# A change to a kernel

A Trainium2 kernel in Tile for eight cores. Each change is traced through the code before it is run; then its result is given, and at the end why.

## The reference

~~~python
import math
import jax, jax.numpy as jnp
from jax import lax
import numpy as np
D_MODEL = 1024
BATCH = 1
SEQ = 2048
DEPTH = 1
MIX_WIDTH = D_MODEL
GLA_WIDTH = MIX_WIDTH // 2
GLA_HEADS = 4
GLA_DV = GLA_WIDTH // GLA_HEADS
GLA_DK = GLA_DV // 2
GLA_KEY_WIDTH = GLA_HEADS * GLA_DK
GATE_RANK = 16
GATE_TAU = 16.0
CHUNK = 64
FNET_WIDTH = MIX_WIDTH - GLA_WIDTH
FNET_GROUPS = 4
FNET_GDIM = FNET_WIDTH // FNET_GROUPS
LN_EPS = 1e-5
RMS_EPS = 1e-6
DEEPNORM_ALPHA = (2.0 * DEPTH) ** 0.25
DEEPNORM_BETA = (8.0 * DEPTH) ** -0.25
_SPLITS = [GLA_KEY_WIDTH,
           GLA_KEY_WIDTH,
           GLA_WIDTH,
           GATE_RANK,
           GATE_RANK,
           GLA_WIDTH,
           FNET_WIDTH,
           FNET_WIDTH]
IN_WIDTH = sum(_SPLITS)
_OFFSETS = list(np.cumsum(_SPLITS)[:-1])
kernel_name = "hybrid_gla_fnet_deepnorm_encoder"
def _gla_chunked(q, k, v, log_a):
    B, S, H, DK = q.shape
    DV = v.shape[-1]
    n = S // CHUNK
    def to_chunks(t):
        return t.reshape(B, n, CHUNK, H, t.shape[-1]).transpose(1, 0, 3, 2, 4)
    qc, kc, vc, gc = (to_chunks(t) for t in (q, k, v, log_a))
    bc = jnp.cumsum(gc, axis=3)
    mask = jnp.tril(jnp.ones((CHUNK, CHUNK), dtype=bool))[:, :, None]
    def step(state, inp):
        qi, ki, vi, bi = inp
        b_last = bi[:, :, -1:, :]
        diff = bi[:, :, :, None, :] - bi[:, :, None, :, :]
        decay = jnp.exp(jnp.where(mask, diff, -jnp.inf))
        scores = jnp.einsum('bhid,bhjd,bhijd->bhij', qi, ki, decay)
        o = (jnp.einsum('bhij,bhjv->bhiv', scores, vi)
             + jnp.einsum('bhid,bhdv->bhiv', qi * jnp.exp(bi), state))
        k_dec = ki * jnp.exp(b_last - bi)
        state = (jnp.exp(b_last)[:, :, 0, :, None] * state
                 + jnp.einsum('bhjd,bhjv->bhdv', k_dec, vi))
        return state, o
    state0 = jnp.zeros((B, H, DK, DV), jnp.float32)
    _, o = lax.scan(step, state0, (qc, kc, vc, bc))
    return o.transpose(1, 0, 3, 2, 4).reshape(B, S, H, DV)
def _layernorm(x, g, b):
    xf = x.astype(jnp.float32)
    mu = jnp.mean(xf, axis=-1, keepdims=True)
    var = jnp.mean(jnp.square(xf - mu), axis=-1, keepdims=True)
    y = (xf - mu) * lax.rsqrt(var + LN_EPS) * g.astype(jnp.float32) + b.astype(jnp.float32)
    return y.astype(x.dtype)
def setup_float32(seed: int = 0) -> dict:
    key = jax.random.key(0)
    ks = jax.random.split(key, 12)
    x = jax.random.normal(ks[0], (BATCH, SEQ, D_MODEL), jnp.float32)
    w_in = jax.random.normal(ks[1], (DEPTH, D_MODEL, IN_WIDTH), jnp.float32) * D_MODEL ** -0.5
    v0, v1 = 2 * GLA_KEY_WIDTH, 2 * GLA_KEY_WIDTH + GLA_WIDTH
    w_in = w_in.at[:, :, v0:v1].multiply(DEEPNORM_BETA)
    w_gate_up_fwd = jax.random.normal(ks[2], (DEPTH, GATE_RANK, GLA_KEY_WIDTH), jnp.float32) * GATE_RANK ** -0.5
    b_gate_fwd = jax.random.normal(ks[3], (DEPTH, GLA_KEY_WIDTH), jnp.float32) * 0.1
    w_gate_up_bwd = jax.random.normal(ks[4], (DEPTH, GATE_RANK, GLA_KEY_WIDTH), jnp.float32) * GATE_RANK ** -0.5
    b_gate_bwd = jax.random.normal(ks[5], (DEPTH, GLA_KEY_WIDTH), jnp.float32) * 0.1
    gla_norm_g = 1.0 + 0.02 * jax.random.normal(ks[6], (DEPTH, GLA_WIDTH), jnp.float32)
    w_fnet = jax.random.normal(ks[7], (DEPTH, FNET_GROUPS, FNET_GDIM, FNET_GDIM), jnp.float32) * FNET_GDIM ** -0.5
    w_out = jax.random.normal(ks[8], (DEPTH, MIX_WIDTH, D_MODEL), jnp.float32) * (MIX_WIDTH ** -0.5 * DEEPNORM_BETA)
    ln_g = 1.0 + 0.02 * jax.random.normal(ks[9], (DEPTH, D_MODEL), jnp.float32)
    ln_b = 0.02 * jax.random.normal(ks[10], (DEPTH, D_MODEL), jnp.float32)
    return {"x": x, "w_in": w_in, "w_gate_up_fwd": w_gate_up_fwd, "b_gate_fwd": b_gate_fwd,
            "w_gate_up_bwd": w_gate_up_bwd, "b_gate_bwd": b_gate_bwd, "gla_norm_g": gla_norm_g,
            "w_fnet": w_fnet, "w_out": w_out, "ln_g": ln_g, "ln_b": ln_b}
def reference_float32(x, w_in, w_gate_up_fwd, b_gate_fwd, w_gate_up_bwd, b_gate_bwd, gla_norm_g,
              w_fnet, w_out, ln_g, ln_b):
    B, S, _ = x.shape
    f32 = jnp.float32
    for l in range(DEPTH):
        proj = jnp.einsum('bsd,de->bse', x, w_in[l])
        q, k, v, gf_lr, gb_lr, z_gla, u, z_fnet = jnp.split(proj, _OFFSETS, axis=-1)
        qh = (q.astype(f32) * (GLA_DK ** -0.5)).reshape(B, S, GLA_HEADS, GLA_DK)
        kh = k.astype(f32).reshape(B, S, GLA_HEADS, GLA_DK)
        vh = v.astype(f32).reshape(B, S, GLA_HEADS, GLA_DV)
        log_af = jax.nn.log_sigmoid(
            jnp.einsum('bsr,rk->bsk', gf_lr.astype(f32), w_gate_up_fwd[l].astype(f32))
            + b_gate_fwd[l].astype(f32)) / GATE_TAU
        log_ab = jax.nn.log_sigmoid(
            jnp.einsum('bsr,rk->bsk', gb_lr.astype(f32), w_gate_up_bwd[l].astype(f32))
            + b_gate_bwd[l].astype(f32)) / GATE_TAU
        log_af = log_af.reshape(B, S, GLA_HEADS, GLA_DK)
        log_ab = log_ab.reshape(B, S, GLA_HEADS, GLA_DK)
        o_fwd = _gla_chunked(qh, kh, vh, log_af)
        flip = lambda t: jnp.flip(t, axis=1)
        o_bwd = flip(_gla_chunked(flip(qh), flip(kh), flip(vh), flip(log_ab)))
        o = o_fwd + o_bwd
        o = o * lax.rsqrt(jnp.mean(jnp.square(o), axis=-1, keepdims=True) + RMS_EPS)
        o = o.reshape(B, S, GLA_WIDTH) * gla_norm_g[l].astype(f32)
        y_gla = o * jax.nn.silu(z_gla.astype(f32))
        ug = u.astype(f32).reshape(B, S, FNET_GROUPS, FNET_GDIM)
        uf = jnp.fft.fft2(ug, axes=(1, 3), norm='ortho').real.astype(f32)
        uf = jnp.einsum('bsgc,gcd->bsgd', uf, w_fnet[l].astype(f32)).reshape(B, S, FNET_WIDTH)
        y_fnet = uf * jax.nn.silu(z_fnet.astype(f32))
        mix = jnp.concatenate([y_gla, y_fnet], axis=-1).astype(x.dtype)
        y = jnp.einsum('bse,ed->bsd', mix, w_out[l])
        x = _layernorm(DEEPNORM_ALPHA * x + y, ln_g[l], ln_b[l])
    return x
_drawn_inputs = setup_float32
def setup_float32(seed=0):
    import zlib
    import numpy as np
    out = dict(_drawn_inputs(seed))
    spreads = {}
    factors = {'w_gate_up_fwd': 4.062,
     'b_gate_fwd': 8.0,
     'w_gate_up_bwd': 3.977,
     'b_gate_bwd': 8.0,
     'gla_norm_g': 8.0,
     'ln_g': 2.85,
     'ln_b': 2.921}
    for name, (base, spread) in spreads.items():
        noise = np.random.default_rng([zlib.crc32(name.encode()), seed]).standard_normal(out[name].shape)
        drawn = base * np.exp(spread * noise) if base else spread * noise
        out[name] = __import__('jax').numpy.asarray(drawn.astype(out[name].dtype))
    for name, factor in factors.items():
        out[name] = (out[name] * factor).astype(out[name].dtype)
    return out
def setup_inputs():
    return {k: jnp.asarray(v).astype(jnp.bfloat16) for k, v in setup_float32(0).items()}
def reference(**inputs):
    out = reference_float32(**{k: v.astype(jnp.float32) for k, v in inputs.items()})
    return jax.tree.map(lambda v: v.astype(jnp.bfloat16), out)
~~~

## The kernel

This version passes the check below.

~~~python
import numpy as np
import ml_dtypes
import concourse.bass as bass
from concourse import mybir
from concourse.replica_groups import get_cc_xor_peer_info
BF = mybir.dt.bfloat16
F32 = mybir.dt.float32
AF = mybir.ActivationFunctionType
ALU = mybir.AluOpType
NPBF = ml_dtypes.bfloat16
S, D = 2048, 1024
GROUPS = [list(range(8))]
ALPHA = 2.0 ** 0.25
KN = 129
def input_shard_spec():
    return {}
def _shared_consts():
    r = np.arange(128)
    i_ = np.eye(128)
    s, t = r[:, None], r[None, :]
    f = -1.0 / 16.0
    parts = {
        "I": i_,
        "ON": np.full((128, 1), f),
        "TF": np.concatenate([(s <= t) * 1.0 - (s <= 63), (s <= t) * 1.0, (s > t) * 1.0], 1) * f,
        "TB": np.concatenate([(s >= t) * 1.0 - (s >= 64), (s >= t) * 1.0, (s < t) * 1.0], 1) * f,
        "MF": (s < t) * 1.0 + 2.0 * (s == t),
        "MB": (s > t) * 1.0,
        "CC": np.cos(2 * np.pi * s * t / 128),
        "SC": np.sin(2 * np.pi * s * t / 128),
        "O1": np.full((128, 128), 1.0 / 128),
    }
    off, o = {}, 0
    for k, v in parts.items():
        off[k] = o
        o += v.shape[1]
    return np.concatenate(list(parts.values()), 1).astype(NPBF), off
def _core_tables():
    n = np.arange(1024) + 0.5
    tabs = []
    for c in range(8):
        k = np.arange(KN) + 128 * c
        th = 2 * np.pi * n[:, None] * k[None, :] / S
        cs = np.cos(th).reshape(8, 128, KN).transpose(1, 0, 2)
        sn = np.sin(th).reshape(8, 128, KN).transpose(1, 0, 2)
        ko = np.concatenate([k[0:128], k[128:0:-1]])
        al = np.cos(np.pi * ko / S)[None].repeat(128, 0) / ALPHA
        be = np.sin(np.pi * ko / S)[None].repeat(128, 0) / ALPHA
        tabs.append(np.concatenate([cs.reshape(128, -1), sn.reshape(128, -1), al, be], 1))
    return np.stack(tabs).astype(NPBF)
def kernel(tc, ins, outs):
    nc = tc.nc
    x, w_in, w_out = ins["x"], ins["w_in"], ins["w_out"]
    out = outs[0]
    cst_np, co = _shared_consts()
    ctab_np = _core_tables()
    cst_d = nc.inline_tensor(cst_np, name="cst_tab")
    ctab_d = nc.inline_tensor(ctab_np, name="core_tab")
    pid = nc.sync.partition_id()
    NCST = cst_np.shape[1]
    NTAB = ctab_np.shape[2]
    PE, ACT, DVE, POOL = (getattr(mybir.EngineType, n) for n in ("PE", "Activation", "DVE", "Pool"))
    with tc.sbuf_pool(name="sb", bufs=1) as sb, tc.psum_pool(name="pp", bufs=8) as pp, tc.manual_schedule(engines={PE, ACT, DVE}):
        def ps(shape, dtype=F32):
            return pp.tile(shape, dtype, tag="ps", name="ps")
        def T(shape, dtype=BF, name=None):
            return sb.tile(shape, dtype, name=name)
        ident = T([128, 128], name="ident")
        cst = T([128, NCST], name="cst")
        xab = T([128, 2, D], name="xab")
        wvg = T([128, 8, 544], name="wvg")
        wbig = T([128, 4, 8, 512], name="wbig")
        wqk, wu, wzg, wzf = (wbig[:, i] for i in range(4))
        wo = T([128, 8, D], name="wo")
        w2 = T([33, 512], name="w2")
        wf = T([128, 512], name="wf")
        tab = T([128, NTAB], name="tab")
        lng = T([128, D], name="lng")
        lnb = T([128, D], name="lnb")
        gg = T([128, 4], name="gg")
        def win(c0, c1, a0=0, a1=8):
            return w_in[0, a0 * 128:a1 * 128, c0:c1].rearrange("(a p) c -> p a c", p=128)
        warm = T([128, 512], name="warm")
        nc.vector.memset(warm[:], 0.0)
        nc.vector.memset(w2[:], 0.0)
        nc.scalar.dma_start(out=ident[:], in_=cst_d[:, 0:128])
        nc.scalar.dma_start(out=wvg[:, 0:2], in_=win(512, 1056, 0, 2))
        nc.scalar.dma_start(out=w2[0:16, 0:256], in_=ins["w_gate_up_fwd"][0, :, :])
        nc.scalar.dma_start(out=w2[16:32, 256:512], in_=ins["w_gate_up_bwd"][0, :, :])
        nc.scalar.dma_start(out=w2[32:33, 0:256], in_=ins["b_gate_fwd"][0:1, :])
        nc.scalar.dma_start(out=w2[32:33, 256:512], in_=ins["b_gate_bwd"][0:1, :])
        nc.sync.dma_start(out=xab[:, 0, :], in_=x[0, bass.ds(pid * 128, 128), :])
        nc.sync.dma_start(out=xab[:, 1, :], in_=x[0, bass.ds(pid * (-128) + 1920, 128), :])
        nc.sync.dma_start(out=wvg[:, 2:5], in_=win(512, 1056, 2, 5))
        nc.sync.dma_start(out=wvg[:, 5:8], in_=win(512, 1056, 5, 8))
        nc.sync.dma_start(out=wqk[:, :, 256:512], in_=win(256, 512))
        nc.sync.dma_start(out=cst[:], in_=cst_d[:, :])
        nc.sync.dma_start(out=wu, in_=win(1568, 2080))
        nc.sync.dma_start(out=wqk[:, :, 0:256], in_=win(0, 256))
        nc.sync.dma_start(out=wzg, in_=win(1056, 1568))
        nc.sync.dma_start(out=wzf, in_=win(2080, 2592))
        def load_after(prod, dst, src):
            ld = nc.sync.dma_start(out=dst, in_=src)
            tc.add_manual_dep(ld.ins, prod.ins.name, mybir.DependencyInfo(mybir.DependencyClass.Sync, mybir.DependencyReason.DATA), reason="load")
        def C(name, lo=0, n=128):
            return cst[:, co[name] + lo: co[name] + lo + n]
        eps_r = T([128, 1], F32, name="eps_r")
        eps_l = T([128, 1], F32, name="eps_l")
        nc.vector.memset(eps_r[:], 1e-6)
        nc.vector.memset(eps_l[:], 1e-5 / ALPHA ** 2)
        gT = T([33, 256], name="gT")
        nc.vector.memset(gT[32:33, :], 1.0)
        nc.scalar.preload_act_table_set("natural_log_exp_and_others")
        mm = nc.tensor.matmul
        pw = ps([128, 512])
        def keep_warm(k, n=512):
            for _ in range(k):
                mm(pw[:, 0:n], lhsT=warm[:, 0:128], rhs=warm[:, 0:n], start=True, stop=True)
        keep_warm(10)
        xT = T([128, 8, 256], name="xT")
        for t in range(2):
            p = ps([128, 8, 128], BF)
            for d in range(8):
                nc.tensor.transpose(p[:, d, :], xab[:, t, d * 128:(d + 1) * 128], ident[:])
            if t == 0:
                nc.vector.tensor_copy(xT[:, :, 0:128], p[:])
            else:
                nc.scalar.copy(xT[:, :, 128:256], p[:])
        xTr = T([128, 8, 128], name="xTr")
        nc.gpsimd.tensor_copy(xTr[:], xT[:, :, 255:127:-1])
        keep_warm(4)
        pg = ps([32, 256])
        pv = [ps([128, 512]) for _ in range(2)]
        L, v = [None, None], [None, None]
        def decay():
            p, y = [], []
            for t in range(2):
                p.append(ps([128, 512]))
                mm(p[t][:], lhsT=gT[:, t * 128:(t + 1) * 128], rhs=w2[:], start=True, stop=True)
            for t in range(2):
                y.append(sb.tile([128, 512], F32, name="gy", tag="f512", bufs=2))
                nc.vector.tensor_scalar(y[t][:], p[t][:], -40.0, None, op0=ALU.max)
                nc.scalar.activation(y[t][:], y[t][:], AF.Exp, scale=-1.0)
                nc.scalar.activation(y[t][:], y[t][:], AF.Ln, bias=1.0)
            for t in range(2):
                L[t] = T([128, 512], name=f"L{t}")
                nc.vector.scalar_tensor_tensor(L[t][:], p[t][:], -1.0, y[t][:], op0=ALU.mult, op1=ALU.max)
        def vpart(t, d0, d1):
            for d in range(d0, d1):
                mm(pv[t][:], lhsT=xT[:, d, t * 128:(t + 1) * 128], rhs=wvg[:, d, 0:512], start=d == 0, stop=d == 7)
        for d0, d1 in ((0, 2), (2, 5), (5, 8)):
            for d in range(d0, d1):
                mm(pg[:], lhsT=wvg[:, d, 512:544], rhs=xT[:, d, :], start=d == 0, stop=d == 7)
            if d1 == 8:
                nc.vector.tensor_copy(gT[0:32, :], pg[:])
            vpart(0, d0, d1)
            if d1 < 8:
                vpart(1, d0, d1)
        decay()
        vpart(1, 5, 8)
        for t in range(2):
            v[t] = T([128, 512], name=f"v{t}")
            nc.scalar.copy(v[t][:], pv[t][:])
        def projT(w, c0):
            p = ps([128, 2, 256])
            for j in range(2):
                for d in range(8):
                    mm(p[:, j, :], lhsT=w[:, d, c0 + j * 128:c0 + (j + 1) * 128], rhs=xT[:, d, :], start=d == 0, stop=d == 7)
            return p
        qT = T([128, 2, 2, 128], name="qT")
        kT = T([128, 2, 2, 128], name="kT")
        p = projT(wqk, 256)
        nc.vector.tensor_copy(kT[:].rearrange("p a t i -> p a (t i)"), p[:])
        send = T([128, 8, 2, 66], name="send")
        s5 = send[:].rearrange("p (e h) s f -> p e h s f", h=2)
        ens, kds = [], []
        for t in range(2):
            p = ps([128, 512])
            mm(p[:, 0:256], lhsT=C("TF", 256), rhs=L[t][:, 0:256], start=True, stop=True)
            mm(p[:, 256:512], lhsT=C("TB", 256), rhs=L[t][:, 256:512], start=True, stop=True)
            en = sb.tile([128, 2, 256], BF, name="en", tag="en", bufs=2)
            nc.scalar.activation(en[:].rearrange("p a b -> p (a b)"), p[:], AF.Exp)
            ens.append(en)
        pt = ps([128, 4, 2])
        for dr in range(2):
            for a in range(2):
                for t in range(2):
                    s = t if dr == 0 else 1 - t
                    mm(pt[:, dr * 2 + a, s:s + 1], lhsT=L[t][:, dr * 256 + a * 128:dr * 256 + (a + 1) * 128],
                       rhs=C("ON", 0, 1), start=True, stop=True)
        dec = T([128, 4, 2], F32, name="dec")
        nc.scalar.activation(dec[:], pt[:], AF.Exp)
        for vh in range(2):
            nc.vector.tensor_copy(s5[:, :, vh, :, 64], dec[:])
            nc.vector.tensor_tensor(s5[:, :, vh, :, 65], dec[:], s5[:, :, vh, :, 64], op=ALU.subtract)
        pk = ps([128, 2, 2, 128], BF)
        for t in range(2):
            for a in range(2):
                nc.tensor.transpose(pk[:, t, a, :], kT[:, a, t, :], ident[:])
        for t in range(2):
            kd = sb.tile([128, 2, 256], BF, name="kd", tag="kd", bufs=2)
            nc.vector.tensor_tensor(kd[:], pk[:, t].rearrange("p a i -> p (a i)").unsqueeze(1).broadcast_to([128, 2, 256]), ens[t][:], op=ALU.mult)
            kds.append(kd)
        pA = ps([128, 512])
        for d in range(6):
            mm(pA[:], lhsT=xT[:, d, 0:128], rhs=wu[:, d, :], start=d == 0, stop=False)
        for t in range(2):
            p = ps([128, 2, 4, 64])
            for dr in range(2):
                for h in range(4):
                    r0 = 64 * (h % 2)
                    mm(p[r0:r0 + 64, dr, 2 * (h // 2):2 * (h // 2) + 2, :].rearrange("p a f -> p (a f)"), lhsT=kds[t][:, dr, h * 64:(h + 1) * 64],
                       rhs=v[t][:, h * 128:(h + 1) * 128], start=True, stop=True)
            nc.vector.tensor_copy(send[:, 0:4, t, 0:64], p[:, 0])
            last = nc.scalar.copy(send[:, 4:8, 1 - t, 0:64], p[:, 1])
        recv = T([128, 8, 2, 66], name="recv")
        with tc.collective(replica_groups=GROUPS, shared_outs=[recv[:]], sems=1) as cc:
            inc = cc.remote_dma_broadcast_einops(recv[:].rearrange("p r s f -> p r (s f)"), send[:].rearrange("p r s f -> p r (s f)"),
                                                 remote_sem=cc.sems[0], rearrange="R P S F -> S P R F")
            cc.wait_inc(cc.sems[0], inc, acquire=[recv[:]])
        load_after(last, wf[:].rearrange("p (g d) -> p g d", g=4), ins["w_fnet"][0].rearrange("g c d -> c g d"))
        load_after(last, gg[:], ins["gla_norm_g"][0, :].rearrange("(h p) -> p h", p=128))
        load_after(last, tab[:], ctab_d[bass.ds(pid, 1), :, :].rearrange("o p f -> p (o f)"))
        for d in range(6, 8):
            mm(pA[:], lhsT=xT[:, d, 0:128], rhs=wu[:, d, :], start=False, stop=d == 7)
        ua = T([128, 512], F32, name="ua")
        nc.scalar.copy(ua[:], pA[:])
        pB = ps([128, 512])
        for d in range(8):
            mm(pB[:], lhsT=xTr[:, d, :], rhs=wu[:, d, :], start=d == 0, stop=d == 7)
        umine = T([128, 1024], name="umine")
        nc.vector.tensor_tensor(umine[:, 0:512], ua[:], pB[:], op=ALU.add)
        nc.vector.tensor_tensor(umine[:, 512:1024], ua[:], pB[:], op=ALU.subtract)
        uall = T([128, 8, 1024], name="uall")
        with tc.collective(replica_groups=GROUPS, shared_outs=[uall[:]], sems=1) as cc:
            inc = cc.remote_dma_broadcast_einops(uall[:], umine[:], remote_sem=cc.sems[0], repeat="R p f -> S p R f")
            cc.wait_inc(cc.sems[0], inc, acquire=[uall[:]])
        ggb = T([128, 4, 128], name="ggb")
        nc.vector.tensor_scalar(ggb[:], gg[:].unsqueeze(2).broadcast_to([128, 4, 128]), 1.0 / ALPHA, None, op0=ALU.mult)
        ab = tab[:, 16 * KN:16 * KN + 512].rearrange("p (a k) -> p a k", a=2)
        def silu(w, t):
            ts = slice(t * 128, (t + 1) * 128)
            p = ps([128, 4, 128])
            for j in range(4):
                for d in range(8):
                    mm(p[:, j, :], lhsT=w[:, d, j * 128:(j + 1) * 128], rhs=xT[:, d, ts], start=d == 0, stop=d == 7)
            s = sb.tile([128, 4, 128], BF, name="sz", tag="sz", bufs=4)
            nc.scalar.activation(s[:], p[:], AF.Silu)
            return s
        def gate_g(t):
            s = silu(wzg, t)
            szg = T([128, 4, 128], name=f"szg{t}")
            nc.vector.tensor_tensor(szg[:], s[:], ggb[:], op=ALU.mult)
            return szg
        def gate_f(t):
            s = silu(wzf, t)
            szf = T([128, 4, 2, 128], name=f"szf{t}")
            for q in range(2):
                nc.vector.tensor_tensor(szf[:, :, q, :], s[:], ab[:, q, t * 128:(t + 1) * 128].unsqueeze(1).broadcast_to([128, 4, 128]), op=ALU.mult)
            return szf
        dsum = T([128, 8, 2], F32, name="dsum")
        st = T([128, 16, 64], F32, name="st")
        back = T([128, 8, 2, 64], name="back")
        nc.vector.memset(st[:, 0, :], 0.0)
        nc.vector.tensor_tensor(dsum[:], recv[:, :, :, 64], recv[:, :, :, 65], op=ALU.add)
        order = [(r, 0) for r in range(8)] + [(r, 1) for r in range(7, -1, -1)]
        def step(i):
            r, s = order[i]
            nc.vector.scalar_tensor_tensor(st[:, i + 1, :], st[:, i, :], dsum[:, r, s:s + 1], recv[:, r, s, 0:64], op0=ALU.mult, op1=ALU.add)
            if i == 6:
                nc.gpsimd.tensor_copy(back[:, :, 0, :], st[:, 0:8, :])
        for i in range(3):
            step(i)
        p = projT(wqk, 0)
        nc.vector.tensor_scalar(qT[:].rearrange("p a t i -> p a (t i)"), p[:], 0.125, None, op0=ALU.mult)
        Adiag, qS, qms, kms, factors = [[None, None], [None, None]], [], [], [], []
        for dr in range(2):
            ex = T([128, 2, 2, 2, 128], name=f"ex{dr}")
            nx = T([128, 2, 2, 128], name=f"nx{dr}")
            for t in range(2):
                p = ps([128, 2, 256])
                for a in range(2):
                    mm(p[:, a, :], lhsT=L[t][:, dr * 256 + a * 128:dr * 256 + (a + 1) * 128],
                       rhs=C("TB" if dr else "TF", 0, 256), start=True, stop=True)
                nc.scalar.activation(ex[:, t].rearrange("p a k i -> p a (k i)"), p[:], AF.Exp)
                nc.scalar.activation(nx[:, t], p[:, :, 0:128], AF.Exp, scale=-1.0)
            qm = T([128, 2, 2, 128], name=f"qm{dr}")
            km = T([128, 2, 2, 128], name=f"km{dr}")
            qs = T([128, 2, 2, 128], name=f"qs{dr}")
            for t in range(2):
                factors.append((qm[:, t], qT[:, :, t, :], ex[:, t, :, 0, :]))
                factors.append((km[:, t], kT[:, :, t, :], nx[:, t]))
            for t in range(2):
                factors.append((qs[:, t], qT[:, :, t, :], ex[:, t, :, 1, :]))
            qS.append(qs)
            qms.append(qm)
            kms.append(km)
        for i, (o, f0, f1) in enumerate(factors):
            nc.vector.tensor_tensor(o, f0, f1, op=ALU.mult)
            step(i + 3)
        last = nc.vector.tensor_copy(back[:, :, 1, :], st[:, 15:7:-1, :])
        Sin = T([128, 2, 8, 64], name="Sin")
        with tc.collective(replica_groups=GROUPS, shared_outs=[Sin[:]], sems=1) as cc:
            inc = cc.remote_dma_broadcast_einops(Sin[:], back[:], remote_sem=cc.sems[0], rearrange="R P S s F -> S P s R F")
            cc.wait_inc(cc.sems[0], inc, acquire=[Sin[:]])
        wov = w_out[0].rearrange("(a p) d -> p a d", p=128)
        load_after(last, wo[:, 0:4], wov[:, 0:4])
        load_after(last, wo[:, 4:8], wov[:, 4:8])
        load_after(last, lng[:], ins["ln_g"][0, :].partition_broadcast(128))
        load_after(last, lnb[:], ins["ln_b"][0, :].partition_broadcast(128))
        nc.scalar.preload_act_table_set("silu_and_others")
        szgA = gate_g(0)
        for dr in range(2):
            m = C("MB" if dr else "MF").unsqueeze(1).broadcast_to([128, 4, 128])
            for j in range(2):
                r = slice(64 * j, 64 * j + 64)
                p = ps([128, 2, 2, 128])
                for t in range(2):
                    for a in range(2):
                        mm(p[:, t, a, :], lhsT=kms[dr][r, t, a, :], rhs=qms[dr][r, t, a, :], start=True, stop=True)
                A = T([128, 2, 2, 128], name=f"A{dr}{j}")
                nc.vector.tensor_tensor(A[:].rearrange("p t a i -> p (t a) i"), p[:].rearrange("p t a i -> p (t a) i"), m, op=ALU.mult)
                Adiag[dr][j] = A
        szgB = gate_g(1)
        szfA = gate_f(0)
        szfB = gate_f(1)
        m1 = T([128, 512], name="m1")
        m2 = T([128, 512], name="m2")
        nm2 = T([128, 512], name="nm2")
        p = ps([128, 512])
        mm(p[:], lhsT=C("CC"), rhs=wf[:], start=True, stop=True)
        nc.scalar.activation(m1[:], p[:], AF.Copy, scale=1.0 / 512)
        p = ps([128, 512])
        mm(p[:], lhsT=C("SC"), rhs=wf[:], start=True, stop=True)
        nc.scalar.activation(m2[:], p[:], AF.Copy, scale=1.0 / 512)
        nc.scalar.activation(nm2[:], p[:], AF.Copy, scale=-1.0 / 512)
        nc.scalar.preload_act_table_set("natural_log_exp_and_others")
        mix = T([128, 8, 256], name="mix")
        dv = tab[:, 0:16 * KN].rearrange("p (e a k) -> p e a k", e=2, a=8)
        rt = T([128, 4, 2, KN], name="rt")
        o2s, poss = [], []
        def attend(t):
            o2 = sb.tile([128, 2, 256], BF, name="o2", tag="o2", bufs=2)
            pos = []
            for j in range(2):
                po = ps([128, 2, 128])
                r = slice(64 * j, 64 * j + 64)
                first = True
                for a in range(2):
                    h = 2 * a + j
                    for dr in range(2):
                        mm(po[:, a, :], lhsT=v[t][:, h * 128:(h + 1) * 128], rhs=Adiag[dr][j][:, t, a, :], start=first, stop=False)
                        first = False
                for a in range(2):
                    for dr in range(2):
                        s = t if dr == 0 else 1 - t
                        mm(po[:, a, :], lhsT=Sin[r, s, dr * 4 + a * 2:dr * 4 + a * 2 + 2, :].rearrange("p h f -> p (h f)"),
                           rhs=qS[dr][r, t, a, :], start=False, stop=a == 1 and dr == 1)
                nc.scalar.activation(o2[:, j], po[:].rearrange("p a i -> p (a i)"), AF.Square)
                pos.append(po)
            o2s.append(o2)
            poss.append(pos)
        def rms(t, szg):
            pm = ps([128, 2, 2, 128])
            mm(pm[:].rearrange("p j a i -> p (j a i)"), lhsT=C("O1"), rhs=o2s[t][:].rearrange("p j f -> p (j f)"), start=True, stop=True)
            rr = sb.tile([128, 2, 2, 128], F32, name="rr", tag="f512", bufs=2)
            nc.scalar.activation(rr[:], pm[:], AF.Ln, bias=eps_r[:])
            nc.scalar.activation(rr[:], rr[:], AF.Exp, scale=-0.5)
            o = T([128, 4, 128], name=f"on{t}")
            for j in range(2):
                nc.vector.tensor_tensor(o[:, j:4:2, :], poss[t][j][:], rr[:, j], op=ALU.mult)
            nc.vector.tensor_tensor(mix[:, 0:4, t * 128:(t + 1) * 128], o[:], szg[:], op=ALU.mult)
        def dft(g):
            p = ps([128, 2, KN])
            for e in range(2):
                for a in range(8):
                    mm(p[:, e, :], lhsT=uall[:, a, e * 512 + g * 128:e * 512 + (g + 1) * 128], rhs=dv[:, e, a, :], start=a == 0, stop=a == 7)
            nc.vector.tensor_copy(rt[:, g], p[:])
        def fnet(t, gs):
            p2 = ps([128, 2, 2, 128])
            sl = slice(0, 128) if t == 0 else slice(128, 0, -1)
            for gi, g in enumerate(gs):
                c = slice(g * 128, (g + 1) * 128)
                for q, mo in ((0, nm2 if t == 0 else m2), (1, m2 if t == 0 else nm2)):
                    mm(p2[:, gi, q, :], lhsT=m1[:, c], rhs=rt[:, g, q, sl], start=True, stop=False)
                    mm(p2[:, gi, q, :], lhsT=mo[:, c], rhs=rt[:, g, 1 - q, sl], start=False, stop=True)
            return p2
        def fnet_mix(t, gs, p2, szf):
            yt = sb.tile([128, 2, 2, 128], BF, name="yt", tag="yt", bufs=2)
            nc.vector.tensor_tensor(yt[:], p2[:], szf[:, gs[0]:gs[0] + 2], op=ALU.mult)
            nc.vector.tensor_tensor(mix[:, 4 + gs[0]:6 + gs[0], t * 128:(t + 1) * 128], yt[:, :, 0, :], yt[:, :, 1, :], op=ALU.add)
        dft(0)
        attend(0)
        dft(1)
        rms(0, szgA)
        attend(1)
        dft(2)
        rms(1, szgB)
        p01 = fnet(0, (0, 1))
        fnet_mix(0, (0, 1), p01, szfA)
        dft(3)
        res = T([128, 2, D], name="res")
        rall = [wbig[:, 0:2].rearrange("p w a c -> p (w a c)").rearrange("p (r d) -> p r d", r=8), uall[:]]
        masks = [get_cc_xor_peer_info(r, r).peer_dma_mask for r in range(8)]
        total = sum(bin(m).count("1") for m in masks)
        def out_gla(t):
            ph = []
            for n in range(2):
                p = ps([128, 512])
                hs = slice(n * 512, (n + 1) * 512)
                mm(p[:], lhsT=ident[:], rhs=xab[:, t, hs], start=True, stop=False)
                for e in range(4):
                    mm(p[:], lhsT=mix[:, e, t * 128:(t + 1) * 128], rhs=wo[:, e, hs], start=False, stop=False)
                ph.append(p)
            return ph
        def finish_tile(cc, t, ph):
            stt = sb.tile([128, 2, 6], F32, name="stt", tag="stt", bufs=2)
            for n in range(2):
                hs = slice(n * 512, (n + 1) * 512)
                for e in (4, 5, 6, 7):
                    mm(ph[n][:], lhsT=mix[:, e, t * 128:(t + 1) * 128], rhs=wo[:, e, hs], start=False, stop=e == 7)
                nc.vector.bn_stats(stt[:, n, :], ph[n][:])
            mv = sb.tile([128, 2], F32, name="mv", tag="mv", bufs=2)
            nc.vector.bn_aggr(mv[:], stt[:].rearrange("p a b -> p (a b)"))
            rs = sb.tile([128, 1], F32, name="rs", tag="rs", bufs=2)
            nc.scalar.activation(rs[:], mv[:, 1:2], AF.Ln, bias=eps_l[:])
            nc.scalar.activation(rs[:], rs[:], AF.Exp, scale=-0.5)
            hn = sb.tile([128, D], F32, name="hn", tag="hn", bufs=1)
            cuts = (0, 256, D)
            for n in range(2):
                bs = slice(n * 512, (n + 1) * 512)
                nc.vector.scalar_tensor_tensor(hn[:, bs], ph[n][:], mv[:, 0:1], lng[:, bs], op0=ALU.subtract, op1=ALU.mult)
                hs = slice(cuts[n], cuts[n + 1])
                if n == 1:
                    nc.vector.scalar_tensor_tensor(res[:, t, 256:512], hn[:, 256:512], rs[:], lnb[:, 256:512], op0=ALU.mult, op1=ALU.add)
                    nc.vector.scalar_tensor_tensor(res[:, t, bs], hn[:, bs], rs[:], lnb[:, bs], op0=ALU.mult, op1=ALU.add)
                else:
                    nc.vector.scalar_tensor_tensor(res[:, t, hs], hn[:, hs], rs[:], lnb[:, hs], op0=ALU.mult, op1=ALU.add)
                sem = cc.sems[2 * t + n]
                for arm in tc.SwitchCoreId([POOL], n=128):
                    r = arm.logical % 8
                    peer = get_cc_xor_peer_info(arm.logical, r)
                    slot = r if t == 0 else 7 - r
                    cc.remote_dma(rall[t][:, slot, hs], res[:, t, hs], remote_sem=sem, pid=peer.peer_pid,
                                  routing_id=peer.peer_routing_id, dma_engine_mask=peer.peer_dma_mask)
                    if r == 0:
                        cc.wait_inc(sem, total, acquire=[rall[t][:, :, hs]])
                with tc.If(pid == 0):
                    nc.sync.dma_start(out=out[0, t * 1024:(t + 1) * 1024, hs].rearrange("(r p) d -> p r d", p=128), in_=rall[t][:, :, hs])
        with tc.collective(replica_groups=GROUPS, shared_outs=rall, sems=4) as cc:
            ph = out_gla(0)
            p23 = fnet(0, (2, 3))
            fnet_mix(0, (2, 3), p23, szfA)
            finish_tile(cc, 0, ph)
            p01 = fnet(1, (0, 1))
            p23 = fnet(1, (2, 3))
            fnet_mix(1, (0, 1), p01, szfB)
            fnet_mix(1, (2, 3), p23, szfB)
            finish_tile(cc, 1, out_gla(1))
~~~

## The check

Each version is built for the chip and then run in the instruction-level simulator with its race detector on. The run must end, and the outputs must be finite and agree with the reference within bounds. A version can fail by a data race, a semaphore race, a deadlock, NaN or inf, wrong values, a read of memory that it has not written, or a refusal by the build. The simulator fills memory that was never written with NaN and refuses most reads of bytes that still belong to an earlier tile. Tile gives a tile its slot at its first write; tiles of one tag take their slots in the order in which the code first writes them, while other ready work may be reordered; a deadlock over slots is found when the kernel is built.

## Change 1, to the kernel above

~~~diff
--- before.py
+++ after.py
@@ -43,10 +43,9 @@
         th = 2 * np.pi * n[:, None] * k[None, :] / S
         cs = np.cos(th).reshape(8, 128, KN).transpose(1, 0, 2)
         sn = np.sin(th).reshape(8, 128, KN).transpose(1, 0, 2)
-        ko = np.concatenate([k[0:128], k[128:0:-1]])
-        al = np.cos(np.pi * ko / S)[None].repeat(128, 0) / ALPHA
-        be = np.sin(np.pi * ko / S)[None].repeat(128, 0) / ALPHA
-        tabs.append(np.concatenate([cs.reshape(128, -1), sn.reshape(128, -1), al, be], 1))
+        al = np.cos(np.pi * k / S)[None].repeat(128, 0)
+        be = np.sin(np.pi * k / S)[None].repeat(128, 0)
+        tabs.append(np.concatenate([cs.reshape(128, -1), sn.reshape(128, -1), al, be, be, -al], 1))
     return np.stack(tabs).astype(NPBF)
 def kernel(tc, ins, outs):
     nc = tc.nc
@@ -237,7 +236,7 @@
             cc.wait_inc(cc.sems[0], inc, acquire=[uall[:]])
         ggb = T([128, 4, 128], name="ggb")
         nc.vector.tensor_scalar(ggb[:], gg[:].unsqueeze(2).broadcast_to([128, 4, 128]), 1.0 / ALPHA, None, op0=ALU.mult)
-        ab = tab[:, 16 * KN:16 * KN + 512].rearrange("p (a k) -> p a k", a=2)
+        ab = tab[:, 16 * KN:20 * KN].rearrange("p (w a k) -> p w a k", w=2, a=2)
         def silu(w, t):
             ts = slice(t * 128, (t + 1) * 128)
             p = ps([128, 4, 128])
@@ -253,11 +252,7 @@
             nc.vector.tensor_tensor(szg[:], s[:], ggb[:], op=ALU.mult)
             return szg
         def gate_f(t):
-            s = silu(wzf, t)
-            szf = T([128, 4, 2, 128], name=f"szf{t}")
-            for q in range(2):
-                nc.vector.tensor_tensor(szf[:, :, q, :], s[:], ab[:, q, t * 128:(t + 1) * 128].unsqueeze(1).broadcast_to([128, 4, 128]), op=ALU.mult)
-            return szf
+            return silu(wzf, t)
         dsum = T([128, 8, 2], F32, name="dsum")
         st = T([128, 16, 64], F32, name="st")
         back = T([128, 8, 2, 64], name="back")
@@ -327,13 +322,14 @@
         m1 = T([128, 512], name="m1")
         m2 = T([128, 512], name="m2")
         nm2 = T([128, 512], name="nm2")
+        mscale = 1.0 / (512 * ALPHA)
         p = ps([128, 512])
         mm(p[:], lhsT=C("CC"), rhs=wf[:], start=True, stop=True)
-        nc.scalar.activation(m1[:], p[:], AF.Copy, scale=1.0 / 512)
+        nc.scalar.activation(m1[:], p[:], AF.Copy, scale=mscale)
         p = ps([128, 512])
         mm(p[:], lhsT=C("SC"), rhs=wf[:], start=True, stop=True)
-        nc.scalar.activation(m2[:], p[:], AF.Copy, scale=1.0 / 512)
-        nc.scalar.activation(nm2[:], p[:], AF.Copy, scale=-1.0 / 512)
+        nc.scalar.activation(m2[:], p[:], AF.Copy, scale=-mscale)
+        nc.scalar.activation(nm2[:], p[:], AF.Copy, scale=mscale)
         nc.scalar.preload_act_table_set("natural_log_exp_and_others")
         mix = T([128, 8, 256], name="mix")
         dv = tab[:, 0:16 * KN].rearrange("p (e a k) -> p e a k", e=2, a=8)
@@ -375,20 +371,20 @@
             for e in range(2):
                 for a in range(8):
                     mm(p[:, e, :], lhsT=uall[:, a, e * 512 + g * 128:e * 512 + (g + 1) * 128], rhs=dv[:, e, a, :], start=a == 0, stop=a == 7)
-            nc.vector.tensor_copy(rt[:, g], p[:])
-        def fnet(t, gs):
-            p2 = ps([128, 2, 2, 128])
+            for w in range(2):
+                tt = sb.tile([128, 2, KN], F32, name="tt", tag="tt", bufs=2)
+                nc.vector.tensor_tensor(tt[:], p[:], ab[:, w], op=ALU.mult)
+                nc.vector.tensor_tensor(rt[:, g, w], tt[:, 0], tt[:, 1], op=ALU.add)
+        def fnet(t):
+            p2 = ps([128, 4, 128])
             sl = slice(0, 128) if t == 0 else slice(128, 0, -1)
-            for gi, g in enumerate(gs):
+            for g in range(4):
                 c = slice(g * 128, (g + 1) * 128)
-                for q, mo in ((0, nm2 if t == 0 else m2), (1, m2 if t == 0 else nm2)):
-                    mm(p2[:, gi, q, :], lhsT=m1[:, c], rhs=rt[:, g, q, sl], start=True, stop=False)
-                    mm(p2[:, gi, q, :], lhsT=mo[:, c], rhs=rt[:, g, 1 - q, sl], start=False, stop=True)
+                mm(p2[:, g, :], lhsT=m1[:, c], rhs=rt[:, g, 0, sl], start=True, stop=False)
+                mm(p2[:, g, :], lhsT=(m2 if t == 0 else nm2)[:, c], rhs=rt[:, g, 1, sl], start=False, stop=True)
             return p2
-        def fnet_mix(t, gs, p2, szf):
-            yt = sb.tile([128, 2, 2, 128], BF, name="yt", tag="yt", bufs=2)
-            nc.vector.tensor_tensor(yt[:], p2[:], szf[:, gs[0]:gs[0] + 2], op=ALU.mult)
-            nc.vector.tensor_tensor(mix[:, 4 + gs[0]:6 + gs[0], t * 128:(t + 1) * 128], yt[:, :, 0, :], yt[:, :, 1, :], op=ALU.add)
+        def fnet_mix(t, p2, szf):
+            nc.vector.tensor_tensor(mix[:, 4:8, t * 128:(t + 1) * 128], p2[:], szf[:], op=ALU.mult)
         dft(0)
         attend(0)
         dft(1)
@@ -396,13 +392,11 @@
         attend(1)
         dft(2)
         rms(1, szgB)
-        p01 = fnet(0, (0, 1))
-        fnet_mix(0, (0, 1), p01, szfA)
         dft(3)
         res = T([128, 2, D], name="res")
         rall = [wbig[:, 0:2].rearrange("p w a c -> p (w a c)").rearrange("p (r d) -> p r d", r=8), uall[:]]
         masks = [get_cc_xor_peer_info(r, r).peer_dma_mask for r in range(8)]
-        total = sum(bin(m).count("1") for m in masks)
+        total = sum(bin(m).count("1") for m in masks[1:])
         def out_gla(t):
             ph = []
             for n in range(2):
@@ -425,35 +419,39 @@
             rs = sb.tile([128, 1], F32, name="rs", tag="rs", bufs=2)
             nc.scalar.activation(rs[:], mv[:, 1:2], AF.Ln, bias=eps_l[:])
             nc.scalar.activation(rs[:], rs[:], AF.Exp, scale=-0.5)
-            hn = sb.tile([128, D], F32, name="hn", tag="hn", bufs=1)
-            cuts = (0, 256, D)
-            for n in range(2):
-                bs = slice(n * 512, (n + 1) * 512)
-                nc.vector.scalar_tensor_tensor(hn[:, bs], ph[n][:], mv[:, 0:1], lng[:, bs], op0=ALU.subtract, op1=ALU.mult)
-                hs = slice(cuts[n], cuts[n + 1])
+            nb = sb.tile([128, 1], F32, name="nb", tag="nb", bufs=2)
+            hn = sb.tile([128, 512], F32, name="hn", tag="hn", bufs=2)
+            hb = sb.tile([128, 512], BF, name="hb", tag="hb", bufs=2)
+            nc.vector.scalar_tensor_tensor(hn[:], ph[0][:], mv[:, 0:1], lng[:, 0:512], op0=ALU.subtract, op1=ALU.mult)
+            nc.vector.tensor_scalar(nb[:], mv[:, 0:1], rs[:], -1.0, op0=ALU.mult, op1=ALU.mult)
+            nc.scalar.activation(hb[:], ph[1][:], AF.Identity, scale=rs[:], bias=nb[:])
+            nc.vector.scalar_tensor_tensor(res[:, t, 0:256], hn[:, 0:256], rs[:], lnb[:, 0:256], op0=ALU.mult, op1=ALU.add)
+            for n, hs in enumerate((slice(0, 256), slice(256, D))):
                 if n == 1:
                     nc.vector.scalar_tensor_tensor(res[:, t, 256:512], hn[:, 256:512], rs[:], lnb[:, 256:512], op0=ALU.mult, op1=ALU.add)
-                    nc.vector.scalar_tensor_tensor(res[:, t, bs], hn[:, bs], rs[:], lnb[:, bs], op0=ALU.mult, op1=ALU.add)
-                else:
-                    nc.vector.scalar_tensor_tensor(res[:, t, hs], hn[:, hs], rs[:], lnb[:, hs], op0=ALU.mult, op1=ALU.add)
+                    nc.vector.tensor_tensor(hb[:], hb[:], lng[:, 512:1024], op=ALU.mult)
+                    nc.vector.tensor_tensor(res[:, t, 512:1024], hb[:], lnb[:, 512:1024], op=ALU.add)
                 sem = cc.sems[2 * t + n]
+                rest = slice(1, 8) if t == 0 else slice(0, 7)
+                own = 0 if t == 0 else 7
                 for arm in tc.SwitchCoreId([POOL], n=128):
                     r = arm.logical % 8
-                    peer = get_cc_xor_peer_info(arm.logical, r)
-                    slot = r if t == 0 else 7 - r
-                    cc.remote_dma(rall[t][:, slot, hs], res[:, t, hs], remote_sem=sem, pid=peer.peer_pid,
-                                  routing_id=peer.peer_routing_id, dma_engine_mask=peer.peer_dma_mask)
                     if r == 0:
-                        cc.wait_inc(sem, total, acquire=[rall[t][:, :, hs]])
+                        cc.wait_entry_barrier(synchronizes=[rall[t][:, :, hs]])
+                        cc.wait_inc(sem, total, acquire=[rall[t][:, rest, hs]])
+                    else:
+                        peer = get_cc_xor_peer_info(arm.logical, r)
+                        cc.remote_dma(rall[t][:, r if t == 0 else 7 - r, hs], res[:, t, hs], remote_sem=sem, pid=peer.peer_pid,
+                                      routing_id=peer.peer_routing_id, dma_engine_mask=peer.peer_dma_mask)
                 with tc.If(pid == 0):
-                    nc.sync.dma_start(out=out[0, t * 1024:(t + 1) * 1024, hs].rearrange("(r p) d -> p r d", p=128), in_=rall[t][:, :, hs])
+                    ov = out[0, t * 1024:(t + 1) * 1024, hs].rearrange("(r p) d -> p r d", p=128)
+                    nc.sync.dma_start(out=ov[:, own], in_=res[:, t, hs])
+                    nc.sync.dma_start(out=ov[:, rest], in_=rall[t][:, rest, hs])
         with tc.collective(replica_groups=GROUPS, shared_outs=rall, sems=4) as cc:
             ph = out_gla(0)
-            p23 = fnet(0, (2, 3))
-            fnet_mix(0, (2, 3), p23, szfA)
+            pA = fnet(0)
+            pB = fnet(1)
+            fnet_mix(0, pA, szfA)
+            fnet_mix(1, pB, szfB)
             finish_tile(cc, 0, ph)
-            p01 = fnet(1, (0, 1))
-            p23 = fnet(1, (2, 3))
-            fnet_mix(1, (0, 1), p01, szfB)
-            fnet_mix(1, (2, 3), p23, szfB)
             finish_tile(cc, 1, out_gla(1))
~~~

### Trace

1. The diff in order.
 - `_core_tables`: drops `ko` and the ALPHA division; the tail becomes `al, be, be, -al`, each KN wide.
 - `ab`: now a `[128, 2, 2, 129]` view of `tab`.
 - `gate_f`: returns the raw Silu tile of tag `sz`; the `szf` tiles go.
 - `m1`, `m2`, `nm2`: new scales.
 - `dft`: two products and two adds per group, new tag `tt`, writing `rt[:, g, w]`.
 - `fnet`: one bank `[128, 4, 128]` per t, 16 matmuls; `fnet_mix`: one product; `yt` goes.
 - `total`: `masks[1:]`.
 - `finish_tile`: `hn` halved with two buffers, new `nb` and `hb`, half of the normalisation on ScalarE.
 - Exchange: core 0 no longer sends to itself, `wait_entry_barrier` is added, and two stores replace one.
 - Tail: `fnet(0)` and `fnet(1)` both come before the first `finish_tile`.

2. Table width. Columns are 8·129 + 8·129 + 4·129 = 2580 = 20·KN, and `ab` takes 16·129 = 2064 to 2580. NTAB follows the array shape. With w outer and a inner, `ab[:, 0]` = (al, be) and `ab[:, 1]` = (be, -al). `ab[:, w]` is `[128, 2, 129]`, the shape of `p` in `dft`. `tab` is filled by `load_after(last, tab[:], ...)` before any `dft`. In bounds and written.

3. `dft` operands. `tensor_tensor(tt[:], p[:], ab[:, w])` has one PSUM and one SBUF input, which VectorE may take; GpSimd is not involved. Group g = 0, w = 0 takes `tt` slot 0, w = 1 slot 1; g = 1 w = 0 takes slot 0 again, whose last reader is the add one trip back on the same engine. g = 3 w = 1 ends in slot 1. `p` is 2·129·4 = 1032 bytes, inside one 2 KiB bank. `rt[:, g, w]` covers w = 0, 1 for all four g, so `fnet` reads only written bytes.

4. What `rt` holds. Let P = `p[:, 0]` (cosine sums of the symmetric half of u) and Q = `p[:, 1]` (sine sums of the antisymmetric half). With positions n + 0.5, the transform of row k is X = (P − iQ)(al + i·be). Real part: al·P + be·Q, which is `rt[:, g, 0]`. Imaginary part: be·P − al·Q, which is `rt[:, g, 1]`. Both match the new lines.

5. Which sign must the second product in `fnet` have? The channel transform multiplies by cos φ − i·sin φ, so the real part for row k is Re·cos + Im·sin. For t = 0 the rows are k itself, so the answer is C·Re + S·Im. The passing kernel agrees: its t = 0 gives al(C·P − S·Q) + be(C·Q + S·P) = C(al·P + be·Q) + S(be·P − al·Q), with its `m2` being +S and `nm2` being −S. For t = 1 the rows are 2048 − k, Im is negated, and the answer is C·Re − S·Im.

6. The new code: `activation(m2[:], p[:], AF.Copy, scale=-mscale)` makes `m2` = −S, and `nm2` with `scale=mscale` is +S. `fnet` picks `(m2 if t == 0 else nm2)`. So t = 0 gets C·Re − S·Im, and t = 1 gets C·Re + S·Im. Could a sign elsewhere compensate? `mscale = 1.0 / (512 * ALPHA)` is positive; `SC` is +sin in the shared table; the `sn` part is +sin; `-al` was already consumed in forming Im. `umine` is unchanged, sum then difference. Nothing restores the sign: each row k receives the FNet value of row 2048 − k.

7. Is the error large enough to be seen? `uf` has variance about 1/2, split evenly between the Re and Im terms, so flipping one gives an error of standard deviation about 2·0.5 = 1 before the gate. After silu (rms about 0.6), `w_out` with its 0.595 and half of the 1024 rows, that is about 0.25. The residual sum has about 1.19 from x and about 2 from GLA (norm gain multiplied by 8), in all about 2.3. The relative error is near 11 percent across nearly all rows, far above bf16 rounding. The bounds are not printed, yet this is not a rounding-scale difference.

8. Gate tag. `sz` has 4 buffers and four `silu` calls: `szgA`, `szgB`, then `szfA`, `szfB`. The last two keep their slots until `fnet_mix`, and no fifth tile asks for one. No deadlock there. ALPHA, formerly in the tables, is now in `mscale`, applied once.

9. PSUM slots. At the tail `ph` holds 2, `pA` and `pB` 2, and later `out_gla(1)` 2: six of eight, with `poss` released after each `rms`. In `fnet` each g opens and closes its own 128 columns before the next `start=True`, so the clearing of bits over the whole bank, which the Trainium skill's page "PSUM — Partial Sum Buffer" describes, meets only finished groups. In `out_gla` each open group has its own bank.

10. `finish_tile`. `nb` = mean·rs·(−1), and `hb` = ph[1]·rs + nb in bf16, then times `lng`, plus `lnb`: the right normalisation. `hn` is 512 wide, read at 0:256 and 256:512, both written by the first line. Scale and bias as `[128, 1]` pointers are legal on ScalarE per the Trainium skill's page "ScalarE: Activation LUTs". `res` columns 0:256 are sent at n = 0, and 256:512 and 512:1024 are written before n = 1. Two buffers of `hn` total the old 4 KiB, and `hb` plus `tt` (about 4.1 KiB) is less than the removed `szf` and `yt` (6 KiB).

11. Exchange. `get_cc_xor_peer_info(arm.logical, r)` with r = logical mod 8 targets core 0 of the group. Seven senders give `masks[1:]`, the amount waited for. For t = 0 core 0's own slot is 0 and `rest` is 1..7; for t = 1 its own slot is 7 and `rest` is 0..6. The stores take `res[:, t, hs]` for `own` and the acquired slots for `rest`, covering all 8 row blocks. Core 0's barrier wait names the whole region before its wait on `sem`. How the builder counts repeated entry-barrier waits is not printed; nothing printed shows a conflict.

12. Weighing. Spaces, slots, bounds and semaphore counts hold on the printed lines. One fault is certain on every schedule: the sine matrices `m2` and `nm2` carry opposite signs to those `fnet` expects, giving finite numbers that put mirrored rows into the FNet half. The forecast is a run that ends, with outputs off by roughly a tenth of their scale.

Verdict before the run: it gives wrong values (chance of passing: 4 in 100).

### Result

The version gave wrong values.

~~~text
AssertionError: relative error 1.065978e-01 > 2e-2
assert 0.10659781762753655 < 0.02
~~~

## Trying a fix

Steps 5 and 6 of the trace found this fault: `scale=-mscale` makes `m2` = −S and `nm2` = +S, while `fnet` takes `m2` for t = 0. The message's relative error, 1.065978e-01 against the bound 2e-2, fits the roughly 11 percent of step 7. The two scales must trade signs.

~~~diff
--- before.py
+++ after.py
@@ -329,6 +329,6 @@
         p = ps([128, 512])
         mm(p[:], lhsT=C("SC"), rhs=wf[:], start=True, stop=True)
-        nc.scalar.activation(m2[:], p[:], AF.Copy, scale=-mscale)
-        nc.scalar.activation(nm2[:], p[:], AF.Copy, scale=mscale)
+        nc.scalar.activation(m2[:], p[:], AF.Copy, scale=mscale)
+        nc.scalar.activation(nm2[:], p[:], AF.Copy, scale=-mscale)
         nc.scalar.preload_act_table_set("natural_log_exp_and_others")
         mix = T([128, 8, 256], name="mix")
~~~

With `m2` = +S and `nm2` = −S, `fnet` gives C·Re + S·Im for t = 0 and C·Re − S·Im for t = 1, as the passing kernel does. Shapes, slots and semaphore counts stay as they were, and the failing run already reached the comparison of values. The remaining risk is a smaller numerical error hidden under the first, such as the bf16 rounding of `rt` and `hb`, which should stay below 2e-2. Chance of passing: 94 in 100.

The patched version passed the check.

The patched version passed, so the run confirms that the two swapped scales were the fault and that no second one above the bound was hidden; it was not run on a chip. The patch cures the arithmetic and gives up no part of the change: the twiddle stays ahead of the channel product, with one product per tile in `fnet_mix`. No other printed place carries the same slip.

## Why change 1 failed

The rule comes from the reference: the real part of `fft2` for row k is C·Re + S·Im, and for row 2048 − k the sign of Im changes. The old `m2`, with `1.0 / 512`, was +S, and the two old products per group, weighted afterwards by `al` and `be`, expanded to that same sum.

A chip would be harmed too, since the code itself computes the wrong sum.

The trace in hindsight. The forecast was right. Steps 5 and 6 decided it: the required signs were derived and then compared with the two scales.

Step 1's "16 matmuls" for `fnet` holds for the two calls together; one call makes 8. Step 10 is slightly high, padding aside: "`hb` plus `tt` (about 4.1 KiB)" is 2048 + 2064 = 4112 bytes, about 4.02 KiB, still below the 6144 bytes of `szf` and `yt`.

Step 11 left open how repeated entry-barrier waits are counted. The patched version keeps the whole exchange and passed, so in the simulator that doubt is closed; on a chip it is not run.

To carry over. When a twiddle is moved from after a matrix product to before it, expand the old and the new expression for each row tile and compare the sign of every sine matrix with the one the consumer selects.
